# A change to a kernel

A Trainium2 kernel in raw Bass. Each change is traced through the code before it is run; then its result is given, and at the end why.

## The inputs

From the reference program:

~~~python
D_MODEL = 1024
BATCH = 1
SEQ = 256
DEPTH = 1
DEC_BATCH = 8
DEC_SEQ = 1
PAST_LEN = 2048
PAGE_SIZE = 128
A_WIDTH = D_MODEL // 2
A_HEADS = 8
A_HEAD_DIM = A_WIDTH // A_HEADS
B_WIDTH = D_MODEL - A_WIDTH
B_GROUPS = 8
MIX_WIDTH = A_WIDTH + B_WIDTH
IN_WIDTH = 2 * A_WIDTH + 3 * B_WIDTH
CHUNK = 128
CONV_W = 3
N_MEM = 256
X_HEADS = 4
X_HEAD_DIM = D_MODEL // X_HEADS
N_EXPERTS = 32
TOP_K = 4
D_EXPERT = D_MODEL
SWIGLU_LIMIT = 7.0
SWIGLU_ALPHA = 1.702
MOE_BLOCK = 128
EPS = 1e-5
kernel_name = "hybrid_spatialgate_shortconv_memxattn_moe_step"
_drawn_inputs = setup_inputs
def setup_inputs(seed: int = 0) -> dict:
    key = jax.random.key(seed)
    ks = jax.random.split(key, 32)
    f32 = jnp.float32
    nrm = lambda k, shape, s: jax.random.normal(k, shape, f32) * s
    gain = lambda k, shape: 1.0 + 0.05 * jax.random.normal(k, shape, f32)
    return {
        "x_prompt": nrm(ks[0], (BATCH, SEQ, D_MODEL), 1.0),
        "x_sample": nrm(ks[1], (DEC_BATCH, DEC_SEQ, D_MODEL), 1.0),
        "mem_prompt": nrm(ks[2], (BATCH, N_MEM, D_MODEL), 1.0),
        "cache_mem_k": nrm(ks[3], (DEPTH, DEC_BATCH, N_MEM, X_HEADS, X_HEAD_DIM), 1.0),
        "cache_mem_v": nrm(ks[4], (DEPTH, DEC_BATCH, N_MEM, X_HEADS, X_HEAD_DIM), 1.0),
        "state_conv": nrm(ks[5], (DEPTH, DEC_BATCH, CONV_W - 1, B_WIDTH), 1.0),
        "g_mix": gain(ks[6], (DEPTH, D_MODEL)),
        "w_in": nrm(ks[7], (DEPTH, D_MODEL, IN_WIDTH), D_MODEL ** -0.5),
        "g_v": gain(ks[8], (DEPTH, A_HEADS, A_HEAD_DIM)),
        "w_spatial": nrm(ks[9], (DEPTH, A_HEADS, CHUNK, CHUNK), CHUNK ** -0.5),
        "b_spatial": gain(ks[10], (DEPTH, A_HEADS, CHUNK)),
        "w_conv": nrm(ks[11], (DEPTH, CONV_W, B_WIDTH), CONV_W ** -0.5),
        "w_out": nrm(ks[12], (DEPTH, MIX_WIDTH, D_MODEL), MIX_WIDTH ** -0.5),
        "g_xattn": gain(ks[13], (DEPTH, D_MODEL)),
        "g_mem": gain(ks[14], (DEPTH, D_MODEL)),
        "w_q": nrm(ks[15], (DEPTH, D_MODEL, D_MODEL), D_MODEL ** -0.5),
        "w_k": nrm(ks[16], (DEPTH, D_MODEL, D_MODEL), D_MODEL ** -0.5),
        "w_v": nrm(ks[17], (DEPTH, D_MODEL, D_MODEL), D_MODEL ** -0.5),
        "w_xo": nrm(ks[18], (DEPTH, D_MODEL, D_MODEL), D_MODEL ** -0.5),
        "g_moe": gain(ks[19], (DEPTH, D_MODEL)),
        "w_router": nrm(ks[20], (DEPTH, D_MODEL, N_EXPERTS), D_MODEL ** -0.5),
        "b_router": nrm(ks[21], (DEPTH, N_EXPERTS), 0.01),
        "w_gate_up": nrm(ks[22], (DEPTH, N_EXPERTS, D_MODEL, 2 * D_EXPERT), D_MODEL ** -0.5),
        "b_gate_up": nrm(ks[23], (DEPTH, N_EXPERTS, 2 * D_EXPERT), 0.02),
        "w_down": nrm(ks[24], (DEPTH, N_EXPERTS, D_EXPERT, D_MODEL), D_EXPERT ** -0.5),
        "b_down": nrm(ks[25], (DEPTH, N_EXPERTS, D_MODEL), 0.02),
        "g_final": gain(ks[26], (D_MODEL,)),
    }
def setup_inputs(seed=0):
    import zlib
    import numpy as np
    out = dict(_drawn_inputs(seed))
    spreads = {}
    factors = {'g_xattn': 4.064, 'b_gate_up': 6.075, 'b_down': 7.036, 'b_router': 3.082}
    for name, (base, spread) in spreads.items():
        noise = np.random.default_rng([zlib.crc32(name.encode()), seed]).standard_normal(out[name].shape)
        drawn = base * np.exp(spread * noise) if base else spread * noise
        out[name] = __import__('jax').numpy.asarray(drawn.astype(out[name].dtype))
    for name, factor in factors.items():
        out[name] = (out[name] * factor).astype(out[name].dtype)
    return out
~~~

## The kernel

This version passes the check below. Parts that the changes do not touch are left out, as marked.

~~~python
from contextlib import ExitStack
import numpy as np
import concourse.bass as bass
from concourse import mybir
from concourse.alu_op_type import AluOpType as ALU
ACT = mybir.ActivationFunctionType
F32 = mybir.dt.float32
I32 = mybir.dt.int32
AX = mybir.AxisListType
P = 128
D = 1024
KT = D // P
NP_ = 256
NS = 8
T = NP_ + NS
TT = 3
NMEM = 256
HEADS = 4
NE = 32
TOPK = 4
SLOTS = 64
RING = 12
SLOT = 2048
UNITS = 6
RING_UNITS = 8
STEP_AT = [4, 10, 16, 22]
ROWS_GU = 2
ROWS_DN = 4
EPS = 1e-5
LIMIT = 7.0
ALPHA = 1.702
PARAM_WIDTH = [("g_mix", 8), ("g_xattn", 8), ("g_mem", 8), ("g_moe", 8), ("g_final", 8), ("g_v", 4),
               ("w_conv", 12), ("w00", 4), ("state", 64), ("b_sp", 512), ("router", 256), ("b_router", 32),
               ("b_gu", 512)]
PARAM_AT = {}
# ... lines 36 to 39 left out
NPARAM = _at
NGAIN = PARAM_AT["g_v"][0]
IN_CHUNKS = [2, 3, 0, 1, 4, 5, 8, 9, 6, 7]
FRONT_CHUNKS = ([("w_k", c) for c in range(4)] + [("w_v", c) for c in range(4)]
# ... lines 44 to 46 left out
NF = len(FRONT_CHUNKS)
CHUNK_AT = {key: n for n, key in enumerate(FRONT_CHUNKS)}
FIRST_PARTS = [(0, 2), (2, 4)]
GROUPS = ([("k", 0), ("k", 1), ("k", 2), "mem_ssq"] + [("k", m) for m in range(3, 8)]
# ... lines 51 to 60 left out
G = {name: n for n, name in enumerate(GROUPS)}
NG = len(GROUPS)
CONSTS = 10
LOGITS = NE + 8
NO_LOGIT = 1e30
FIRST_BANK = 6
HALVED = 14
LAST_PARTS = [(0, 2, 0, 1024), (2, 4, 0, 1024), (4, 6, 0, 1024), (6, 8, 0, 512), (6, 8, 512, 1024)]
ARENA = 23280
KEPT = 3 * D
LAST_BANKS = (5, 1)
FINAL_BANKS = (0, 2, 3, 6, 7, 4, 5, 1)
SCALED_EARLY = (0, 1, 2, 5)
SCALED_LATE = (3, 4, 6, 7)
def build(nc, x_t, mem_t, w_k, w_v, w_in, w_out, w_q, w_xo, kc, vc, w_gu, w_dn, params, ws_t,
# ... lines 76 to 78 left out
    with ExitStack() as ctx:
        def sb(name, shape, dt=F32):
            return ctx.enter_context(nc.sbuf_tensor(name, shape, dt))
        def sem(name):
            return ctx.enter_context(nc.semaphore(name))
        ring = sb("ring", [P, RING, SLOT])
        resid = sb("resid", [P, KT, T])
        par = sb("par", [P, NPARAM])
        ones = sb("ones", [P, P])
        ident = sb("ident", [P, P])
        before = sb("before", [P, P])
# ... lines 90 to 99 left out
        rstd = sb("rstd", [P, 2, T])
# ... lines 101 to 104 left out
        def view(at, *shape):
            n = int(np.prod(shape))
            v = arena[:, at:at + n]
            if len(shape) == 2:
                v = v.rearrange("p (a b) -> p a b", a=shape[0])
            elif len(shape) == 3:
                v = v.rearrange("p (a b c) -> p a b c", a=shape[0], b=shape[1])
            elif len(shape) == 4:
                v = v.rearrange("p (a b c d) -> p a b c d", a=shape[0], b=shape[1], c=shape[2])
            return v
# ... lines 115 to 190 left out
        ps = ctx.enter_context(nc.psum_tensor("ps", [P, 8, 512], F32))
        def bank(name):
            return ps[:, G[name] % 8, :]
        def par_of(name):
            a, b = PARAM_AT[name]
            return par[:, a:b]
# ... lines 197 to 214 left out
        y_stored = sem("y_stored")
# ... lines 216 to 266 left out
        t_read = sem("t_read")
        g_ready = sem("g_ready")
        u_ready = sem("u_ready")
        ug_ready = sem("ug_ready")
        sig_ready = sem("sig_ready")
        hid_ready = sem("hid_ready")
        d_done = sem("d_done")
        y_left = sem("y_left")
        y_right = sem("y_right")
        side_filled = sem("side_filled")
        side_copied = sem("side_copied")
        c_filled = sem("c_filled")
        c_added = sem("c_added")
        final_ssq = sem("final_ssq")
        y_done = sem("y_done")
        rstd_spread = sem("rstd_spread")
        early_scaled = sem("early_scaled")
        late_scaled = sem("late_scaled")
        ga_filled = sem("ga_filled")
        ga_copied = sem("ga_copied")
        half_used = sem("half_used")
        kept_in = sem("kept_in")
        half_landed = [sem(f"half_landed{n}") for n in range(RING_UNITS)]
        first_copied = sem("first_copied")
        left_done = sem("left_done")
        last_landed = [sem(f"last_landed{n}") for n in range(len(LAST_PARTS))]
        free_slot = NF % RING
        scaled = ring[:, free_slot:free_slot + 2, :].rearrange("p a n -> p (a n)")[:, 0:KT * T].rearrange(
            "p (k t) -> p k t", k=KT)
        block = ctx.enter_context(nc.Block())
        def front_free(eng, n):
            kind, c = FRONT_CHUNKS[n]
            if kind == "kc" and c < NS - 1:
                eng.wait_ge(kc_used, c + 1)
            elif kind == "vc" and c < NS - 1:
                eng.wait_ge(vc_used, c + 1)
            else:
                last = {"w_k": ("k", 2 * c + 1), "w_v": ("v", c, 1), "w_in": ("in", 2 * c + 1),
                        "w_out": ("out", 2 * c + 1), "w_q": ("q", 2 * c + 1), "w_xo": ("xo", 2 * c + 1),
                        "kc": "sS", "vc": "oS"}[kind]
                eng.wait_ge(grp, G[last] + 1)
        def unit_buffer(n):
            if n < 2:
                return arena[:, unit_at[n]:unit_at[n] + 2 * SLOT]
            s = (NF + 2 * (n - 2)) % RING
            return ring[:, s:s + 2, :].rearrange("p a n -> p (a n)")
        def columns(t, first):
            pairs = t[:].rearrange("p a (q c) -> p a q c", c=2)
            return pairs[:, :, bass.ds(first, 1), :].rearrange("p a q c -> p a (q c)")
        def hot(t):
            return t[:].rearrange("p a (e s) -> p a e s", e=2)
        @block.sync
        def _(sp):
            def last_rows():
                return w_gu[NE - 3, KT - 2:KT].rearrange("k p n -> (k p) n").rearrange("(p j) n -> p (j n)", j=ROWS_GU)
            for part, (k, k_end) in enumerate(FIRST_PARTS):
                sp.dma_start(mem_raw[:, k:k_end, :], mem_t[:, k:k_end, :]).then_inc(mem_in[part], 16)
                sp.dma_start(ring[:, 0, 256 * k:256 * k_end], w_k[0, :, 256 * k:256 * k_end]).then_inc(
                    part_landed[part], 16)
            half = 256 * KT // 2
            sp.dma_start(ring[:, 1, 0:half], w_k[1, :, 0:half]).then_inc(part_landed[2], 16)
            sp.dma_start(mem_raw[:, KT // 2:, :], mem_t[:, KT // 2:, :]).then_inc(mem_in[2], 16)
            for n in range(2):
                sp.dma_start(ring[:, n, half:], w_k[n, :, half:]).then_inc(landed[n], 16)
            for n, (kind, c) in enumerate(FRONT_CHUNKS):
                if n == 2:
                    sp.dma_start(resid[:], x_t).then_inc(x_in, 16)
                if n < 2:
                    continue
                if (kind, c) == ("kc", 0):
                    sp.dma_start(kept[:], last_rows()[:, 2 * SLOT - KEPT:]).then_inc(kept_in, 16)
                if n >= RING:
                    front_free(sp, n - RING)
                sp.dma_start(ring[:, n % RING, :], front_dram[kind][c]).then_inc(landed[n % RING], 16)
            def gate_up(expert, number, u):
                n = number % RING_UNITS
                rows = w_gu[bass.ds(expert, 1), 2 * u:2 * u + 2].rearrange("a k p n -> (a k p) n")
                src = rows.rearrange("(p j) n -> p (j n)", j=ROWS_GU)
                sp.dma_start(unit_buffer(n), src).then_inc(unit_landed[n], 16)
            def down_rows(expert, u):
                rows = w_dn[bass.ds(expert, 1), 4 * u:4 * u + 4].rearrange("a k p n -> (a k p) n")
                return rows.rearrange("(p j) n -> p (j n)", j=ROWS_DN)
            def down(expert, number, u):
                n = number % RING_UNITS
                sp.dma_start(unit_buffer(n), down_rows(expert, u)).then_inc(unit_landed[n], 16)
            def first_units(n):
                if n == 0:
                    sp.wait_ge(grp, G["sS"] + 1)
                    sp.wait_ge(mix_stored, 48)
                elif n == 1:
                    sp.wait_ge(grp, G[("o", 7)] + 1)
                    sp.wait_ge(kv_stored, 32)
                else:
                    front_free(sp, NF - RING + 2 * (n - 2))
                    front_free(sp, NF - RING + 2 * (n - 2) + 1)
                gate_up(n // 4, n, n % 4)
            def unit_free(e, n):
                if n == 0:
                    sp.wait_ge(w_used, e * 4 - 1)
                elif n == 1:
                    sp.wait_ge(d_done, e - 1)
                elif n == 5:
                    sp.wait_ge(gu_done, e + 1)
                else:
                    sp.wait_ge(w_used, e * 4 + n - 2)
            def step(e, i, expert, next_expert, units=range(UNITS)):
                for n in units:
                    unit_free(e, n)
                    if n < 4:
                        gate_up(next_expert, STEP_AT[i] + n, n)
                    else:
                        down(expert, STEP_AT[i] + n, n - 4)
            for n in (0, 2, 3, 4, 5, 1, 6, 7):
                first_units(n)
            def rows_of(number):
                e, u = divmod(number - RING_UNITS, UNITS)
                if u < 2:
                    return down_rows(e, u)
                rows = w_gu[e + 2, 2 * (u - 2):2 * (u - 2) + 2].rearrange("k p n -> (k p) n")
                return rows.rearrange("(p j) n -> p (j n)", j=ROWS_GU)
# ... lines 387 to 418 left out
            unit_free(last_step, 3)
            n = (STEP_AT[0] + 3) % RING_UNITS
            sp.dma_start(unit_buffer(n)[:, 0:2 * SLOT - KEPT], last_rows()[:, 0:2 * SLOT - KEPT]).then_inc(unit_landed[n], 16)
            step(last_step, 0, NE - 4, NE - 3, range(4, UNITS))
            for i in range(1, 3):
                step(last_step + i, i, NE - 4 + i, NE - 3 + i)
            for part, (k, k_end, c, c_end) in enumerate(LAST_PARTS):
                if k == 0:
                    sp.wait_ge(w_used, turns * 16 + 11)
                elif k == 4:
                    sp.wait_ge(d_done, turns * 4 + 2)
                u = k // 4
                by_row = [v.rearrange("p (k n) -> p k n", n=D)[:, k % 4:k % 4 + k_end - k, c:c_end]
                          for v in (unit_buffer((STEP_AT[3] + u) % RING_UNITS), down_rows(NE - 1, u))]
                sp.dma_start(by_row[0], by_row[1]).then_inc(last_landed[part], 16)
            for m in (0, 4):
                sp.wait_ge(y_done, m // 2 + 1)
                sp.dma_start(y_t[:, m:m + 2, :], resid[:, m:m + 2, :]).then_inc(y_stored, 16)
            sp.wait_ge(y_done, 4)
            sp.dma_start(y_t[:, 6, :], resid[:, 6, :]).then_inc(y_stored, 16)
            sp.wait_ge(y_stored, 16 * 5)
            sp.wait_ge(kv_stored, 32)
            sp.wait_ge(mix_stored, 48)
        @block.gpsimd
        def _(pool):
            counts = {}
            def step(ins, s=pool_step):
                counts[s.name] = counts.get(s.name, 0) + 1
                ins.then_inc(s, 1)
                pool.wait_ge(s, counts[s.name])
            step(nc.gpsimd.memset(eps[:], EPS), const_ready)
            step(nc.gpsimd.memset(ssum[:, T:], 0.0), const_ready)
            step(nc.gpsimd.memset(ones[:], 1.0), const_ready)
            step(nc.gpsimd.memset(ident[:], 0.0))
            step(nc.gpsimd.memset(blocks[:], 0.0))
            step(nc.gpsimd.affine_select(out=ident[:], in_=ident[:], compare_op=ALU.not_equal, fill=1.0, base=0,
                                    pattern=[[-1, P]], channel_multiplier=1), const_ready)
            step(nc.gpsimd.affine_select(out=before[:], in_=ones[:], compare_op=ALU.is_gt, fill=0.0, base=0,
# ... lines 457 to 464 left out
            step(nc.gpsimd.memset(zp[:, :, 0:2], 0.0), z_zero)
            pool.wait_ge(ws_in, 16)
            step(nc.gpsimd.affine_select(out=ws[:], in_=ws[:], compare_op=ALU.is_ge, fill=0.0, base=0,
                                    pattern=[[0, 8], [1, P]], channel_multiplier=-1), ws_masked)
            pool.wait_ge(grp, G[("v", 3, 1)] + 1)
            step(nc.gpsimd.memset(q_diag[:], 0.0), qd_zero)
            pool.wait_ge(sum_ready, 3)
            step(nc.gpsimd.memset(p_diag[:], 0.0), pd_zero)
            pool.wait_ge(grp, G[("out", 7)] + 1)
            pool.wait_ge(grp, G[("pT", 3)] + 1)
            pool.wait_ge(grp, G["oST"] + 1)
            pool.wait_ge(mix_stored, 48)
            step(nc.gpsimd.memset(lT, 0.0), lt_zero)
            step(nc.gpsimd.memset(top8[:, 2, :], NO_LOGIT), top_filled)
            step(nc.gpsimd.memset(top4[:, :, TOPK:], NO_LOGIT), top_filled)
            step(nc.gpsimd.memset(logits[:, :, NE:], NO_LOGIT), top_filled)
            pool.wait_ge(sum_ready, 4)
            step(nc.gpsimd.memset(h_tok[2][:], 0.0), late_zero)
            step(nc.gpsimd.memset(g_hot[:, 1, :], 0.0), late_zero)
            pool.wait_ge(grp, G[("xo", 7)] + 1)
            step(nc.gpsimd.memset(y_hot[:, 1, :], 0.0), late_zero)
            def build_w(first, number):
                nc.gpsimd.tensor_tensor(hot(w_hot), hot(p_hot), columns(gate, first).unsqueeze(3).to_broadcast([P, TT, 2, SLOTS]),
                                        ALU.mult).then_inc(w_built, 1)
                pool.wait_ge(w_built, number)
                nc.gpsimd.tensor_tensor(columns(rank, first), columns(rank, first),
                                        sixty4[:].unsqueeze(1).to_broadcast([P, TT, 2]), ALU.subtract).then_inc(rank_cut, 1)
                pool.wait_ge(rank_cut, number)
            pool.wait_ge(gate_ready, 1)
            pool.wait_ge(p_built, 1)
            build_w(0, 1)
            pool.wait_ge(ga_filled, 4)
            pool.wait_ge(iters_ready, 2)
            end = pool.value_load(iters[0:1, 0:1], min_val=8, max_val=40)
            with pool.Fori(0, end) as it:
                for part in range(2):
                    pair = it * 2 + part
                    first = (pair + 1) & 15
                    pool.wait_ge(side_filled, pair * 3 + 1 + 1)
                    pool.wait_ge(p_built, pair + 2)
                    build_w(first, pair + 2)
        @block.scalar
        def _(act):
            for credit in (gu_copied, y_left, side_copied):
                act.sem_inc(credit, 1)
            act.dma_start(par[:, 0:NGAIN], params[:, 0:NGAIN]).then_inc(gains_in, 16)
            def emptied_by(name):
                act.wait_ge(emptied, G[name] + 1)
            def root(name, v, mean_of=D):
                act.wait_ge(grp, G[name] + 1)
                ins = nc.scalar.activation(v, bank(name)[:, 0:v.shape[-1]], ACT.Sqrt, bias=eps[:], scale=1.0 / mean_of)
                ins.then_inc(std_ready, 1)
            for half in range(2):
                if half == 0:
                    act.wait_ge(mem_in[0], 16)
                act.wait_ge(mem_in[1 + half], 16)
                nc.scalar.activation(sq[:, 4 * half:4 * half + 4, 0:NMEM], mem_raw[:, 4 * half:4 * half + 4, :],
                                     ACT.Square).then_inc(sq_ready, 1)
            act.wait_ge(const_ready, CONSTS)
            root("mem_ssq", rstd[:, 0, 0:NMEM + 2])
            act.wait_ge(x_in, 16)
            act.wait_ge(sum_ready, 1)
            nc.scalar.activation(sq[:], resid[:], ACT.Square).then_inc(sq_ready, 1)
            act.dma_start(par[:, NGAIN:], params[:, NGAIN:]).then_inc(par_in, 16)
            act.dma_start(ws[:], ws_t).then_inc(ws_in, 16)
# ... lines 530 to 557 left out
            for m in range(KT):
                emptied_by(("out", m))
                nc.scalar.activation(sq[:, m, :], resid[:, m, :], ACT.Square).then_inc(sq_ready, 1)
            root("ssq1", rstd[:, 0, :])
            nc.scalar.activation(warm[:], eps[:], ACT.Exp)
# ... lines 563 to 575 left out
            for m in range(KT):
                emptied_by(("xo", m))
                nc.scalar.activation(sq[:, m, :], resid[:, m, :], ACT.Square).then_inc(sq_ready, 1)
            act.wait_ge(lt_zero, 1)
            act.wait_ge(grp, G["lg"] + 1)
            nc.scalar.activation(lT[:, 0:T], bank("lg")[:, 0:T], ACT.Copy).then_inc(emptied, 1)
            root("ssq2", rstd_tok[:])
            act.wait_ge(mix_stored, 48)
            act.wait_ge(rstd_ready, 4)
            for n in range(6):
# ... lines 586 to 589 left out
                nc.scalar.activation(h_tok[n // 2][0:rows, 512 * (n % 2):512 * (n % 2) + 512], bank(("htok", n))[0:rows],
                                     ACT.Copy, scale=rstd_tok[0:rows, n // 2:n // 2 + 1]).then_inc(tok_copied, 1)
            act.wait_ge(ex_in, 1)
            nc.scalar.activation(ex[:], ex[:], ACT.Exp).then_inc(ex_out, 1)
# ... lines 594 to 599 left out
            def copy_gate_up():
                nc.scalar.activation(gu_sb.rearrange("p (a b) -> p a b", a=2), ps[:, 0:2, :], ACT.Copy).then_inc(gu_copied, 1)
            def copy_gathered(tile, half):
                nc.scalar.activation(xg[tile][:, 4 * half:4 * half + 4, :], ps[:, 5, :].rearrange("p (a b) -> p a b", a=4),
                                     ACT.Copy).then_inc(side_copied, 1)
            def sigmoid(e):
                act.wait_ge(g_ready, e + 1)
                nc.scalar.activation(sig[:], tb[:, :, 0:SLOTS], ACT.Sigmoid, scale=ALPHA).then_inc(sig_ready, 1)
            def four_experts(it, final):
                for i in range(4):
                    e, pair, nxt = it * 4 + i, it * 2 + i // 2, 1 - i // 2
                    pos = pair * 3 + 2 * (i % 2)
                    if i % 2 == 0:
                        act.wait_ge(side_filled, pos + 2)
                        nc.scalar.activation(g_hot[:, i // 2, :], ps[:, 5, 0:T], ACT.Copy).then_inc(side_copied, 1)
                        pos = pos + 1
                    if i % 2 and not final or i == 1:
# ... lines 617 to 633 left out
                    if final and i == 3:
                        for part in range(2):
# ... lines 636 to 639 left out
                            nc.scalar.activation(y_hot[row:row + 64, 1, 512 * part:512 * part + 256],
                                                 ps[0:64, LAST_BANKS[part], 0:256], ACT.Copy).then_inc(y_left, 1)
                        continue
                    act.wait_ge(d_done, e + 1)
                    nc.scalar.activation(y_hot[row:row + 64, i // 2, 0:512], ps[0:64, 4, :], ACT.Copy).then_inc(y_left, 1)
            act.wait_ge(gu_done, 1)
            nc.scalar.activation(gu_sb.rearrange("p (a b) -> p a b", a=2), ps[:, FIRST_BANK:FIRST_BANK + 2, :],
                                 ACT.Copy).then_inc(first_copied, 1)
            with act.Fori(0, turns) as it:
                four_experts(it, False)
            four_experts(turns, True)
            nc.scalar.activation(warm[:], eps[:], ACT.Sqrt)
            for m in range(KT):
                act.wait_ge(c_added, end * 16 + m + 2)
                nc.scalar.activation(h_fm[:, m, :], resid[:, m, :], ACT.Square).then_inc(sq_ready, 1)
            act.wait_ge(final_ssq, 1)
            nc.scalar.activation(rstd[:, 0, 0:T // 4], ps[:, 0, 0:T // 4], ACT.Sqrt, bias=eps[:],
                                 scale=1.0 / D).then_inc(std_ready, 1)
            for m in SCALED_LATE:
                nc.scalar.activation(scaled[:, m, :], resid[:, m, :], ACT.Copy,
                                     scale=par_of("g_final")[:, m:m + 1]).then_inc(late_scaled, 1)
            act.wait_ge(y_done, 2)
            act.dma_start(y_t[:, 2:4, :], resid[:, 2:4, :]).then_inc(y_stored, 16)
            act.wait_ge(y_done, 5)
            act.dma_start(y_t[:, 7, :], resid[:, 7, :]).then_inc(y_stored, 16)
        @block.vector
        def _(dve):
            for credit in (t_read, c_added, y_right):
                dve.sem_inc(credit, 1)
            TTN, TS, STT = nc.vector.tensor_tensor, nc.vector.tensor_scalar, nc.vector.scalar_tensor_tensor
            copy = nc.vector.tensor_copy
            steps = [0]
            def link(ins):
                steps[0] += 1
                ins.then_inc(dve_step, 1)
                dve.wait_ge(dve_step, steps[0])
            def filled(name, width=512):
                dve.wait_ge(grp, G[name] + 1)
                return bank(name)[:, 0:width]
            def bc(v, axis, shape):
                return v.unsqueeze(axis).to_broadcast(shape)
            def add_squares(src, m, first_square):
                if m == 0:
                    return
                dve.wait_ge(sq_ready, first_square + m)
                a = src[:, 0, :] if m == 1 else ssum[:, 0:T]
                ins = TTN(ssum[:, 0:T], a, src[:, m, :], ALU.add)
                if m < KT - 1:
                    link(ins)
                else:
                    ins.then_inc(sum_ready, 1)
            def inverse(n, v):
                dve.wait_ge(std_ready, n)
                nc.vector.reciprocal(v, v).then_inc(rstd_ready, 1)
                dve.wait_ge(rstd_ready, n)
            def build_p(pair):
                slots = slot_no[:].unsqueeze(1).unsqueeze(1).to_broadcast([P, TT, 2, SLOTS])
                ranks = columns(rank, pair).unsqueeze(3).to_broadcast([P, TT, 2, SLOTS])
                TTN(hot(p_hot), slots, ranks, ALU.is_equal).then_inc(p_built, 1)
# ... lines 699 to 706 left out
            for k in range(KT):
                TS(h_fm[:, k, :], resid[:, k, :], par_of("g_mix")[:, k:k + 1], None, ALU.mult).then_inc(h_ready, 1)
            inverse(1, rstd[:, 0, 0:NMEM + 2])
            def mem_key(m):
                TTN(k_fm[:, m, :], filled(("k", m), NMEM), rstd[:, 0, 0:NMEM], ALU.mult).then_inc(emptied, 2 if m == 3 else 1)
            for m in range(5):
                mem_key(m)
# ... lines 714 to 724 left out
            copy(b_split[:], b_gu.rearrange("p e h (b q) -> p q (e h) b", q=ROWS_DN)).then_inc(bias_split, 1)
            TTN(router[:], router[:], bc(par_of("g_moe"), 2, [P, KT, NE]), ALU.mult).then_inc(router_ready, 1)
            def projected(m, n=1):
                TTN(proj[:, m, :], filled(("in", m), T), rstd[:, n, :], ALU.mult).then_inc(emptied, 1)
            for m in range(4, 8):
                projected(m)
# ... lines 731 to 753 left out
            for m in range(4):
                gated = conv[:, m, 0:NP_].rearrange("p (c t) -> p c t", c=2)
                TTN(gated, filled(("sg", m), NP_).rearrange("p (c t) -> p c t", c=2),
                    bc(b_sp[:, m, :], 1, [P, 2, P]), ALU.add).then_inc(emptied, 1)
                link(TS(conv[:, m, NP_:T], proj[:, 4 + m, NP_:T], w00[:, m:m + 1], b_sp[:, m, 0:1], ALU.mult, ALU.add))
                dve.wait_ge(emptied, G[("sg", m)] + 1)
# ... lines 760 to 776 left out
            for m in range(KT):
                TTN(resid[:, m, :], resid[:, m, :], filled(("out", m), T), ALU.add).then_inc(emptied, 1)
                dve.wait_ge(emptied, G[("out", m)] + 1)
                TS(h_fm[:, m, :], resid[:, m, :], par_of("g_xattn")[:, m:m + 1], None, ALU.mult).then_inc(h_ready, 1)
                if m:
                    add_squares(sq, m - 1, 4)
# ... lines 783 to 785 left out
            for m in range(KT):
                TTN(q_fm[:, m, :], filled(("q", m), T), rstd[:, 0, :], ALU.mult).then_inc(emptied, 2 if m == 1 else 1)
            dve.wait_ge(qd_zero, 1)
            dve.wait_ge(emptied, G[("q", 7)] + 1)
            diag = q_diag.rearrange("p k s c -> p k (s c)")[:, :, 0:(NS - 1) * 33 + 1:33]
            copy(diag, q_fm[:, :, NP_:T]).then_inc(qd_ready, 1)
            def normalise(n):
                dve.wait_ge(s_exp, n + 1)
                link(nc.vector.reciprocal(att_s[:, 2 * n:2 * n + 2], att_s[:, 2 * n:2 * n + 2]))
                for hh in range(2):
                    v = probs[:, n % 2, 2 * (n // 2) + hh, :]
                    TS(v, v, att_s[:, 2 * n + hh:2 * n + hh + 1], None, ALU.mult).then_inc(
                        emptied if hh else dve_step, 1)
                steps[0] += 1
# ... lines 800 to 809 left out
            def copy_probs(h):
                copy(probs_t[:, h, :, :], filled(("pT", h)).rearrange("p (m q) -> p m q", m=2)).then_inc(probs_copied, 1)
# ... lines 812 to 818 left out
            def attended(m):
                copy(o_fm[:, m, 0:NP_], filled(("o", m), NP_)).then_inc(emptied, 1)
# ... lines 821 to 884 left out
            def copy_quarter(n):
                dve.wait_ge(ga_filled, n + 1)
                ins = copy(xg[0][:, 2 * n:2 * n + 2, :], bank(("ga", n))[:, 0:256].rearrange("p (a b) -> p a b", a=2))
                ins.then_inc(ga_copied, 1)
# ... lines 889 to 894 left out
            link(nc.vector.reciprocal(gsum, gsum))
            TTN(gate[:], ex[:], bc(gsum, 2, [P, TT, NE]), ALU.mult).then_inc(gate_ready, 1)
            copy_quarter(1)
            copy_quarter(2)
# ... lines 899 to 901 left out
            def combine(n, m):
                dve.wait_ge(c_filled, n + 1)
                TTN(resid[:, m, :], resid[:, m, :], ps[:, 6 + m % 2, 0:T], ALU.add).then_inc(c_added, 1)
            dve.wait_ge(iters_ready, 2)
            end = dve.value_load(iters[0:1, 0:1], min_val=8, max_val=40)
            turns = dve.value_load(iters[0:1, 1:2], min_val=7, max_val=39)
            def swiglu(e, expert, buffer):
# ... lines 909 to 912 left out
                for h in range(2):
                    bias = b_tiles[:, :, bass.ds(expert, 1), h, :].rearrange("p m a b -> p (a b) m")
                    TTN(both[:, :, h, :].rearrange("p (b m) s -> p b m s", b=2),
                        turned[:, :, h, :].rearrange("p (b m) s -> p b m s", b=2),
                        bc(bias, 3, [P, 2, ROWS_DN, SLOTS]), ALU.add).then_inc(t_read, 1)
                    dve.wait_ge(t_read, e * 2 + 2 + h)
                    if h == 0:
# ... lines 920 to 928 left out
            def combine_rows(e, i, rows):
                if rows[0] == 0:
                    dve.wait_ge(c_added, e * 4 + 1)
                for r in rows:
                    combine(e * 4 + r, 4 * (i % 2) + r)
            def combine_last(m):
                if m == 0:
                    dve.wait_ge(c_added, end * 16 + 1)
                dve.wait_ge(c_filled, end * 16 + m + 1)
                TTN(resid[:, m, :], resid[:, m, :], ps[:, FINAL_BANKS[m], 0:T], ALU.add).then_inc(c_added, 1)
            def four_experts(it, final):
                for i in range(4):
# ... lines 941 to 955 left out
                    if final and i == 3:
                        for part in range(2):
# ... lines 958 to 961 left out
                            copy(y_hot[row:row + 64, 1, 512 * part + 256:512 * part + 512],
                                 ps[64:128, LAST_BANKS[part], 0:256]).then_inc(y_right, 1)
                            if part == 0:
                                combine_last(0)
                        continue
                    dve.wait_ge(d_done, e + 1)
                    copy(y_hot[row:row + 64, i // 2, 512:1024], ps[64:128, 4, :]).then_inc(y_right, 1)
            with dve.Fori(0, turns) as it:
                four_experts(it, False)
            four_experts(turns, True)
            for m in range(1, KT):
                combine_last(m)
            dve.wait_ge(c_added, end * 16 + 8 + 1)
            for m in SCALED_EARLY:
                if m == SCALED_EARLY[-1]:
                    inverse(5, rstd[:, 0, 0:T // 4])
                TS(scaled[:, m, :], resid[:, m, :], par_of("g_final")[:, m:m + 1], None, ALU.mult).then_inc(early_scaled, 1)
            dve.wait_ge(early_scaled, len(SCALED_EARLY))
            dve.wait_ge(rstd_spread, 1)
            for m, m_end in ((0, 2), (2, 4), (4, 6), (6, 7), (7, 8)):
                late = sum(n < m_end for n in SCALED_LATE)
                if late:
                    dve.wait_ge(late_scaled, late)
                TTN(resid[:, m:m_end, :].rearrange("p k (q t) -> p k q t", q=4),
                    scaled[:, m:m_end, :].rearrange("p k (q t) -> p k q t", q=4),
                    bc(ps[:, 1:5, 0:T // 4], 1, [P, m_end - m, 4, T // 4]), ALU.mult).then_inc(y_done, 1)
        @block.tensor
        def _(pe):
            for credit in (side_filled,):
                pe.sem_inc(credit, 1)
            mm, turn = nc.tensor.matmul, nc.tensor.transpose
            def keep_busy(b, n):
                for _ in range(n):
                    mm(b[:, 0:P], ones[:], ones[:], start=True, stop=True)
            def begin(name):
                if G[name] >= 8:
                    before_it = GROUPS[G[name] - 8]
                    if before_it[0] == "htok":
                        pe.wait_ge(tok_copied, before_it[1] + 1)
                    elif before_it[0] == "pT":
                        pe.wait_ge(probs_copied, before_it[1] + 1)
                    else:
                        pe.wait_ge(emptied, G[name] - 7)
                return bank(name)
            def chunk(key):
                n = CHUNK_AT[key]
                pe.wait_ge(landed[n % RING], 16 * (n // RING + 1))
                return ring[:, n % RING, :]
            def sum_squares(name, n, width, token_tiles=0):
                b = begin(name)
                pe.wait_ge(sum_ready, n)
                if width:
                    last = mm(b[:, 0:width], ones[:], ssum[:, 0:width], start=True, stop=True)
                for t in range(token_tiles):
                    last = mm(b[:, width + t:width + t + 1], ssum[:, P * t:P * t + P], ones[:, 0:1], start=True, stop=True)
                last.then_inc(grp, 1)
            def project(kind, m, source, c=None, ready=None):
                w = chunk((kind, m // 2)).rearrange("p (k n) -> p k n", k=KT)
                b = begin((kind if c is None else c, m))
                src = source(0)
                width = src.shape[-1]
                for k in range(KT):
                    if ready is not None and ready[1] + k >= 0:
                        pe.wait_ge(ready[0], ready[1] + k + 1)
                    last = mm(b[:, 0:width], w[:, k, P * (m % 2):P * (m % 2) + P], source(k),
                              start=(k == 0), stop=(k == KT - 1))
                last.then_inc(grp, 1)
# ... lines 1029 to 1031 left out
            def keys(m, k_first, k_end):
                for k in range(k_first, k_end):
                    pe.wait_ge(mem_ready, k + 1)
                    last = mm(bank(("k", m))[:, 0:NMEM], first_keys[:, m // 2, k, P * (m % 2):P * (m % 2) + P],
                              mem[:, k, :], start=(k == 0), stop=(k == KT - 1))
                return last
# ... lines 1038 to 1063 left out
            def gained(k):
                return h_fm[:, k, :]
            for m in (4, 5, 6, 7, 0, 1, 2, 3):
                project("w_in", m, gained, "in")
            for m in range(4):
                b = begin(("vssq", m))
                pe.wait_ge(v_sq, m + 1)
                mm(b[:, 0:T], blocks[:], sq[:, m, :], start=True, stop=True).then_inc(grp, 1)
            for m in range(8, 12):
                project("w_in", m, gained, "in")
# ... lines 1074 to 1093 left out
            def mixed(k):
                return proj[:, k if k < 4 else 8 + k, :]
# ... lines 1096 to 1129 left out
            def attend(m):
                b = begin(("o", m))
                pe.wait_ge(probs_copied, m // 2 + 1)
                for mt in range(2):
                    last = mm(b[:, 0:NP_], v_mem[:, mt, P * m:P * m + P], probs_t[:, m // 2, mt, :],
                              start=(mt == 0), stop=(mt == 1))
                last.then_inc(grp, 1)
# ... lines 1137 to 1180 left out
            def to_tokens(n):
                b = begin(("htok", n))
                width = P if n < 4 else NS
                pe.wait_ge(h_ready, 2 * KT + (8 if n % 2 else 4))
                for f in range(4):
                    pair = b[0:width, 2 * P * (f // 2):2 * P * (f // 2) + 2 * P]
                    by_row = pair.rearrange("t (j h i) -> t h i j", j=ROWS_GU, h=2)[:, f % 2]
                    last = turn(by_row,
                                h_fm[:, 4 * (n % 2) + f, P * (n // 2):P * (n // 2) + width], ident[:])
                last.then_inc(grp, 1)
# ... lines 1191 to 1212 left out
            def gather(b, n, parts=range(4), begun=False):
                for at, part in enumerate(parts):
                    first = 512 * n + P * part
                    for t in range(TT):
                        if begun and part == 0:
                            pe.wait_ge(p_built if t == 2 else first_p, 1 if t == 2 else t + 1)
                        last = mm(b[:, P * at:P * at + P], h_tok[t][:, first:first + P], p_hot[:, t, :],
                                  start=(t == 0), stop=(t == TT - 1))
                return last
            pe.wait_ge(late_zero, 3)
            pe.wait_ge(tok_copied, 6)
            def gather_quarter(n):
                return gather(begin(("ga", n)), n // 2, range(2 * (n % 2), 2 * (n % 2) + 2), begun=(n == 0))
            gather_quarter(0).then_inc(ga_filled, 1)
            keep_busy(begin(("ga", 1)), 3)
            def combine(n, r, m, pair):
                if r == 0:
                    pe.wait_ge(c_added, n + 1)
                elif r >= 2:
                    pe.wait_ge(c_added, n + r - 1 + 1)
                mm(ps[:, 6 + m % 2, 0:T], y_hot[:, pair, P * m:P * m + P], g_hot[:, pair, :],
                   start=True, stop=True).then_inc(c_filled, 1)
            def combine_last(m):
                if m == 0:
                    pe.wait_ge(c_added, end * 16 + 1)
                pe.wait_ge(y_left, end * 4 + (1 if m < 4 else 2))
                if m >= 2:
                    pe.wait_ge(y_right, end * 4 + (1 if m < 6 else 2))
                mm(ps[:, FINAL_BANKS[m], 0:T], y_hot[:, 1, P * m:P * m + P], g_hot[:, 1, :],
                   start=True, stop=True).then_inc(c_filled, 1)
            def gate_up_unit(w, u, tile, half, bank=0, in_ring=2 * SLOT):
                for k in (2 * u, 2 * u + 1):
                    for n in range(2):
                        for h in range(2):
                            at = SLOT * (k % 2) + D * h + 512 * n
                            rows = w[:, at:at + 512] if at < in_ring else kept[:, at - in_ring:at - in_ring + 512]
                            last = mm(ps[64 * h:64 * h + 64, bank + n, :], tile[:, k, SLOTS * half:SLOTS * half + SLOTS],
                                      rows, start=(k == 0), stop=(k == KT - 1))
                    yield last
            def turn_gate_up(e):
                pe.wait_ge(first_copied, 1)
                pe.wait_ge(gu_copied, e + 1)
                pe.wait_ge(t_read, e * 2 + 1)
                for f in range(KT):
                    first = P * ROWS_DN * (f // ROWS_DN) + f % ROWS_DN
                    last = turn(ps[:, 2 + f // 4, P * (f % 4):P * (f % 4) + P],
                                gu_sb[:, first:first + ROWS_DN * (P - 1) + 1:ROWS_DN], ident[:])
                last.then_inc(t_done, 1)
            def turn_gates():
                b = begin("gT")
                pe.wait_ge(gate_ready, 1)
                for t in range(TT):
                    last = turn(b[0:NE, P * t:P * t + P], gate[:, t, :], ident[:])
                last.then_inc(grp, 4)
# ... lines 1267 to 1282 left out
            def four_experts(it, final):
                for i in range(4):
                    e, twin = it * 4 + i, it * 2 + i // 2
                    def unit(n):
                        number = STEP_AT[i] + n
                        if RING_UNITS <= number < RING_UNITS + HALVED:
                            pe.wait_ge(half_landed[number % RING_UNITS], 16 * (number // RING_UNITS))
                        pe.wait_ge(unit_landed[number % RING_UNITS], it * 48 + 16 * (number // RING_UNITS + 1))
                        return unit_buffer(number % RING_UNITS)
# ... lines 1292 to 1302 left out
                    def gather_half():
                        pe.wait_ge(side_copied, pos + 1)
                        pe.wait_ge(p_built, twin + 2)
                        gather(ps[:, 5, :], i % 2).then_inc(side_filled, 1)
                    def combine_two(e, i, r):
                        if i % 2 == 0 and r == 0:
                            pe.wait_ge(y_left, e + 1)
                            pe.wait_ge(y_right, e + 1)
                        for n in (r, r + 1):
                            combine(e * 4, n, 4 * (i % 2) + n, 1 - i // 2)
# ... lines 1313 to 1341 left out
                        def last_rows(k, w, at, c):
                            for h in range(2):
                                first = D * at + 512 * c + 256 * h
                                last = mm(ps[64 * h:64 * h + 64, LAST_BANKS[c], 0:256], hid[1][:, k, :], w[:, first:first + 256],
                                          start=(k == 0), stop=(k == KT - 1))
                            return last
# ... lines 1348 to 1373 left out
                        if u == 0 and i % 2 == 0:
                            if early:
                                combine_two(e + 1, i + 1, 2)
                            else:
                                gather_half()
            with pe.Fori(0, turns) as it:
                four_experts(it, False)
            four_experts(turns, True)
            for m in range(1, KT):
                combine_last(m)
            width = T // 4
            for m in range(KT):
                pe.wait_ge(sq_ready, 20 + m)
                for q in range(4):
                    last = mm(ps[32 * q:32 * q + 32, 0, 0:width], ones[:, 0:32], h_fm[:, m, width * q:width * q + width],
                              start=(m == 0), stop=(m == KT - 1), tile_position=(0, 32 * q))
            last.then_inc(final_ssq, 1)
            pe.wait_ge(rstd_ready, 5)
            for q in range(4):
                last = mm(ps[:, 1 + q, 0:width], ones[32 * q:32 * q + 1, :],
                          rstd[32 * q:32 * q + 1, 0, 0:width], start=True, stop=True, tile_position=(32 * q, 0))
            last.then_inc(rstd_spread, 1)
def feature_major(a):
    return np.ascontiguousarray(a.reshape(a.shape[0], -1, P).transpose(2, 1, 0))
def weight_chunks(w):
    k, n = w.shape[0] // P, w.shape[1] // 256
    return np.ascontiguousarray(w.reshape(k, P, n, 256).transpose(2, 1, 0, 3)).reshape(n, P, k * 256)
def kernel(**inputs):
    import concourse.bacc as bacc
    from concourse.bass_utils import run_bass_kernel_spmd
    a = {k: np.asarray(v) for k, v in inputs.items()}
    vec = lambda v: v.reshape(-1, P).T
    heads = lambda v: np.repeat(v, 64, axis=0)
    small = {
        "g_mix": vec(a["g_mix"]), "g_xattn": vec(a["g_xattn"]), "g_mem": vec(a["g_mem"]), "g_moe": vec(a["g_moe"]),
        "g_final": vec(a["g_final"]), "g_v": vec(a["g_v"]), "w_conv": vec(a["w_conv"]),
        "w00": vec(heads(a["w_spatial"][0, :, 0, 0])),
        "state": a["state_conv"][0].reshape(NS, 2, 4, P).transpose(3, 2, 1, 0).reshape(P, 64),
        "b_sp": heads(a["b_spatial"][0]).reshape(4, P, P).transpose(1, 0, 2).reshape(P, 512),
        "b_gu": a["b_gate_up"][0].reshape(NE, 16, P).transpose(2, 0, 1).reshape(P, 512),
# ... lines 1414 to 1433 left out
    for name, v in arrays.items():
        given[f"in_{name}"] = np.ascontiguousarray(v)
        args.append(nc.dram_tensor(f"in_{name}", v.shape, F32, kind="ExternalInput").ap())
    for name, shape in outs.items():
        args.append(nc.dram_tensor(f"out_{name}", shape, F32, kind="ExternalOutput").ap())
# ... lines 1439 to 1450 left out
~~~

## The check

Each version is built for the chip and then run in the instruction-level simulator with its race detector on. The run must end, and the outputs must be finite and agree with the reference within bounds. A version can fail by a data race, a semaphore race, a deadlock, NaN or inf, wrong values, a read of memory that it has not written, or a refusal by the build. The simulator fills memory that was never written with NaN and refuses most reads of bytes that still belong to an earlier tile. The race detector takes semaphore waits and drains, with what follows from them, as order. Queue order serves between TensorE's matmuls and transposes, except in the row-tile case below; on another engine it does not order a compute instruction's write after an earlier compute instruction's read, whatever the distance. It also counts as data races, when nothing orders them, two engines on one PSUM bank and 32-partition quadrant, reads included; two matmuls from different row tiles of one tiling mode into one bank and quadrant; and two Pool instructions in which different Q7 cores both read or both write the same 16 partitions, the cores being counted from each operand's start partition. A wait on an engine's compute instruction covers its earlier compute instructions. Most reads of SBUF or PSUM bytes last written under another tensor's name are refused, padding included.

## Change 1, to the kernel above

~~~diff
--- before.py
+++ after.py
@@ -282,6 +282,8 @@
         rstd_spread = sem("rstd_spread")
         early_scaled = sem("early_scaled")
         late_scaled = sem("late_scaled")
+        y_more = sem("y_more")
+        spread_copied = sem("spread_copied")
         ga_filled = sem("ga_filled")
         ga_copied = sem("ga_copied")
         half_used = sem("half_used")
@@ -293,6 +295,8 @@
         free_slot = NF % RING
         scaled = ring[:, free_slot:free_slot + 2, :].rearrange("p a n -> p (a n)")[:, 0:KT * T].rearrange(
             "p (k t) -> p k t", k=KT)
+        spread = ring[:, free_slot:free_slot + 2, :].rearrange("p a n -> p (a n)")[:, KT * T:KT * T + T].rearrange(
+            "p (q t) -> p q t", q=4)
         block = ctx.enter_context(nc.Block())
         def front_free(eng, n):
             kind, c = FRONT_CHUNKS[n]
@@ -434,8 +438,6 @@
             for m in (0, 4):
                 sp.wait_ge(y_done, m // 2 + 1)
                 sp.dma_start(y_t[:, m:m + 2, :], resid[:, m:m + 2, :]).then_inc(y_stored, 16)
-            sp.wait_ge(y_done, 4)
-            sp.dma_start(y_t[:, 6, :], resid[:, 6, :]).then_inc(y_stored, 16)
             sp.wait_ge(y_stored, 16 * 5)
             sp.wait_ge(kv_stored, 32)
             sp.wait_ge(mix_stored, 48)
@@ -503,6 +505,13 @@
                     pool.wait_ge(side_filled, pair * 3 + 1 + 1)
                     pool.wait_ge(p_built, pair + 2)
                     build_w(first, pair + 2)
+            for m in (6, 7):
+                pool.wait_ge(late_scaled, SCALED_LATE.index(m) + 1)
+                if m == 6:
+                    pool.wait_ge(spread_copied, 1)
+                nc.gpsimd.tensor_tensor(resid[:, m, :].rearrange("p (q t) -> p q t", q=4),
+                                        scaled[:, m, :].rearrange("p (q t) -> p q t", q=4),
+                                        spread, ALU.mult).then_inc(y_more, 1)
         @block.scalar
         def _(act):
             for credit in (gu_copied, y_left, side_copied):
@@ -656,11 +665,16 @@
             nc.scalar.activation(rstd[:, 0, 0:T // 4], ps[:, 0, 0:T // 4], ACT.Sqrt, bias=eps[:],
                                  scale=1.0 / D).then_inc(std_ready, 1)
             for m in SCALED_LATE:
+                if m == SCALED_LATE[-1]:
+                    act.wait_ge(rstd_spread, 2)
+                    nc.scalar.activation(spread, ps[:, 4:8, 0:T // 4], ACT.Copy).then_inc(spread_copied, 1)
                 nc.scalar.activation(scaled[:, m, :], resid[:, m, :], ACT.Copy,
                                      scale=par_of("g_final")[:, m:m + 1]).then_inc(late_scaled, 1)
+            act.wait_ge(y_more, 1)
+            act.dma_start(y_t[:, 6, :], resid[:, 6, :]).then_inc(y_stored, 16)
             act.wait_ge(y_done, 2)
             act.dma_start(y_t[:, 2:4, :], resid[:, 2:4, :]).then_inc(y_stored, 16)
-            act.wait_ge(y_done, 5)
+            act.wait_ge(y_more, 2)
             act.dma_start(y_t[:, 7, :], resid[:, 7, :]).then_inc(y_stored, 16)
         @block.vector
         def _(dve):
@@ -978,13 +992,13 @@
                 TS(scaled[:, m, :], resid[:, m, :], par_of("g_final")[:, m:m + 1], None, ALU.mult).then_inc(early_scaled, 1)
             dve.wait_ge(early_scaled, len(SCALED_EARLY))
             dve.wait_ge(rstd_spread, 1)
-            for m, m_end in ((0, 2), (2, 4), (4, 6), (6, 7), (7, 8)):
+            for m, m_end in ((0, 2), (2, 4), (4, 6)):
                 late = sum(n < m_end for n in SCALED_LATE)
                 if late:
                     dve.wait_ge(late_scaled, late)
                 TTN(resid[:, m:m_end, :].rearrange("p k (q t) -> p k q t", q=4),
                     scaled[:, m:m_end, :].rearrange("p k (q t) -> p k q t", q=4),
-                    bc(ps[:, 1:5, 0:T // 4], 1, [P, m_end - m, 4, T // 4]), ALU.mult).then_inc(y_done, 1)
+                    bc(ps[:, 0:4, 0:T // 4], 1, [P, m_end - m, 4, T // 4]), ALU.mult).then_inc(y_done, 1)
         @block.tensor
         def _(pe):
             for credit in (side_filled,):
@@ -1389,10 +1403,11 @@
                               start=(m == 0), stop=(m == KT - 1), tile_position=(0, 32 * q))
             last.then_inc(final_ssq, 1)
             pe.wait_ge(rstd_ready, 5)
-            for q in range(4):
-                last = mm(ps[:, 1 + q, 0:width], ones[32 * q:32 * q + 1, :],
-                          rstd[32 * q:32 * q + 1, 0, 0:width], start=True, stop=True, tile_position=(32 * q, 0))
-            last.then_inc(rstd_spread, 1)
+            for first_bank in (0, 4):
+                for q in range(4):
+                    last = mm(ps[:, first_bank + q, 0:width], ones[32 * q:32 * q + 1, :],
+                              rstd[32 * q:32 * q + 1, 0, 0:width], start=True, stop=True, tile_position=(32 * q, 0))
+                last.then_inc(rstd_spread, 1)
 def feature_major(a):
     return np.ascontiguousarray(a.reshape(a.shape[0], -1, P).transpose(2, 1, 0))
 def weight_chunks(w):
~~~

### Trace

1. The diff in its order.
- New semaphores `y_more` and `spread_copied`.
- New view `spread`: two ring slots at `free_slot`, columns KT*T to KT*T+T, shaped [P, 4, 66].
- SP loses `wait_ge(y_done, 4)` and the store of `resid[:, 6]`.
- Pool gains, after its Fori, two multiplies into `resid[:, 6]` and `resid[:, 7]`, incrementing `y_more`.
- ACT gains, before scaling m=7, a wait for `rstd_spread` 2 and a copy of banks 4..7 into `spread`. It also gains the store of 6, and its store of 7 now waits for `y_more` 2.
- DVE drops the trips (6,7) and (7,8), and reads banks 0..3 instead of 1..4.
- PE writes the broadcast twice, to banks 0..3 and then 4..7, with two increments of `rstd_spread`.

2. Extent of `spread`. T = 264, so KT*T = 2112 and the view spans columns 2112..2375 of 2*2048 = 4096. `scaled` takes 0..2111, so the two are disjoint. 264 = 4*66, which matches `0:T // 4` of each bank. It is a view of `ring`, so no space is added and no other tensor's name is involved.

3. Who else uses those bytes? `unit_buffer(2)` has s = NF % RING = `free_slot`, so this is buffer 2, and columns past 2111 were not overwritten in the tail before. In the final group the numbers with remainder 2 are 10, 18 and 26. `step` for i = 0..2 covers at most 16+5 = 21. `LAST_PARTS` loads into (22+u) % 8 = 6 and 7. The last load into buffer 2 is therefore number 18, a gate/up unit of the last expert. PE waits for `unit_landed` before reading a unit, and those reads precede the final expert's down product. The ACT write to `spread` waits for `rstd_spread` 2, an increment from a later PE instruction, and a wait on an engine's compute instruction covers its earlier compute instructions. The reads and the DMA are both ordered ahead of the write. `four_experts` is partly left out, but the numbers printed in `step` suffice for the loads.

4. Bank 0 is now a broadcast target. Could PE overwrite it while ACT still reads the sum of squares? ACT's `activation(rstd[:, 0, 0:T // 4], ps[:, 0, 0:T // 4], ACT.Sqrt...)` increments `std_ready`. DVE's `inverse(5, ...)` waits for 5 and increments `rstd_ready`, and PE waits for `rstd_ready` 5. The read is finished before the new write. The earlier sum matmuls into bank 0 are ordered too, through `final_ssq` to ACT and back along the same chain, so the change from column tiles to row tiles has a semaphore between.

5. Banks 4..7, and 1..3, against their last readers. FINAL_BANKS = (0,2,3,6,7,4,5,1), read by DVE in `combine_last`. For m=7 ACT waits for `c_added` end*16+9, then squares and increments `sq_ready`; PE waits for 20+7 = 27 before its last sum matmul. All eight DVE reads are complete by then. The ACT and DVE copies out of LAST_BANKS 5 and 1 are covered by PE's waits on `y_left` and `y_right` end*4+2 (m=6 gives the latter). Nothing is still reading.

6. Row tiles of the new matmuls. In the first group q=0..3 use rows 32q and banks 0,1,2,3; the second uses banks 4,5,6,7 with the same rows. No two row tiles meet in one bank. Each is a K=1 matmul with `start=True`, width 66 and output partitions 0..127, and the operands `ones` and `rstd` start at the same partition 32q. The Trainium skill says TensorE matmuls start and complete in program order, so increment 1 belongs to the end of bank 3 and increment 2 to the end of bank 7.

7. Concurrent PSUM access. DVE waits for `rstd_spread` 1 and reads banks 0..3 while PE may write 4..7: different banks. ACT waits for 2 and reads 4..7 while DVE may read 0..3: different banks. After group two PE writes nothing. Would DVE still touch a bank above 3? Its printed slice is `ps[:, 0:4, 0:T // 4]`, so it does not. The PSUM skill page makes even read against read in one bank a collision; the split between `0:4` and `4:8` avoids it.

8. Legality of operands. ACT reads PSUM [P,4,66] fp32 and writes SBUF of the same shape; the Advanced Engine Details page of the Trainium skill allows one instruction to read several PSUM banks. Pool's `tensor_tensor` takes `resid`, `scaled` and `spread`, all SBUF fp32, so the ban on Pool in PSUM is kept. That is what the ACT copy is for. All operands start at partition 0, so each Q7 core keeps to its own 16 partitions in both multiplies.

9. Pool's inputs. SCALED_LATE = (3,4,6,7). For m=6 the wait is `late_scaled` 2+1 = 3, met by ACT's third scaling, which wrote `scaled[:, 6]` and read `resid[:, 6]`. `spread_copied` 1 covers `spread`. For m=7 the wait is 4, the fourth scaling. The m=7 multiply has no fresh wait on `spread_copied`, but the sequencer already passed it. ACT's squares of `resid` precede these scalings, and DVE's last adds to rows 6 and 7 precede the squares by `c_added`. Reads and writes of `resid` are ordered before Pool's overwrite.

10. DVE trips: (0,2) late 0; (2,4) late 1; (4,6) late 2. `scaled` 0,1,2,5 are its own, covered by `early_scaled` 4; 3 and 4 come from ACT. Rows written are 0..5, disjoint from Pool's 6 and 7. The value is unchanged: bank q holds chunk q of the reciprocal root, and `spread[:, q]` holds bank 4+q, the same chunk.

11. Could ACT's new wait close a cycle? ACT does Sqrt, scales 3,4,6, then waits for `rstd_spread` 2. That needs PE, which needs `rstd_ready` 5, which needs only `std_ready` 5 from ACT, already issued. DVE's inverse waits for nothing late. Then ACT scales 7 and waits for `y_more` 1, which needs `late_scaled` 3 and `spread_copied` 1, both behind it. `y_done` 2 needs `late_scaled` 1. `y_more` 2 needs `late_scaled` 4. No cycle. Pool reaches the tail once its Fori ends, which depends on none of the new semaphores.

12. Counts. `y_done` now reaches 3. Waits are SP 1 and 3 (m=0, m=4) and ACT 2; waits for 4 and 5 are gone. `y_stored`: SP adds 2 stores, ACT 3, total 5*16 = 80, which is what SP waits for. The store of 6 waits for `y_more` 1 and that of 7 for 2. Can the second Pool increment come first? A core finishes its share of the first instruction before the second, so completion over all eight cores keeps order. Rows 0..1, 2..3, 4..5, 6 and 7 are each stored once.

13. Semaphore budget: two are added to a list partly left out, against the 256 on the core, of which some are reserved. No total can be formed, but the printed names are below it.

14. Weighing: no printed line yields a fault. The riskiest access is PE's reuse of bank 0 right after ACT's root, closed by `pe.wait_ge(rstd_ready, 5)`; next is Pool's read of `spread`, closed by `pool.wait_ge(spread_copied, 1)`. The forecast is a pass, with the remaining doubt in unseen lines.

Verdict before the run: it passes the check (chance of passing: 90 in 100).

### Result

The version passed the check. It also gave the right result on a Trainium2 chip.

## Why change 1 passed

A near version failed with a data race:

~~~text
PsumBankConflict: PSUM bank conflict (core 0): Activation READ(ps) and the earlier DVE READ(ps) both use PSUM bank 1, partitions 0-31, and nothing orders them: the earlier instruction is DVE instruction #632 and engine Activation is only synchronized with DVE instructions through #630.
Prior Instruction I-2442 : DVE TensorTensor wait:S[rstd_spread]>=1 out=[dt.float32@resid_set:[[2112, 128], [1, 528]]] in=[dt.float32@ring_set+20480:[[24576, 128], [1, 528]], dt.float32@ps_set+512:[[4096, 128], [0, 2], [512, 4], [1, 66]]] op=AluOpType.mult  update:S[y_done]++1
[cut]
~~~

From that version to this one:

~~~diff
--- before.py
+++ after.py
@@ -667,6 +667,6 @@
             for m in SCALED_LATE:
                 if m == SCALED_LATE[-1]:
-                    act.wait_ge(rstd_spread, 1)
-                    nc.scalar.activation(spread, ps[:, 1:5, 0:T // 4], ACT.Copy).then_inc(spread_copied, 1)
+                    act.wait_ge(rstd_spread, 2)
+                    nc.scalar.activation(spread, ps[:, 4:8, 0:T // 4], ACT.Copy).then_inc(spread_copied, 1)
                 nc.scalar.activation(scaled[:, m, :], resid[:, m, :], ACT.Copy,
                                      scale=par_of("g_final")[:, m:m + 1]).then_inc(late_scaled, 1)
@@ -999,5 +999,5 @@
                 TTN(resid[:, m:m_end, :].rearrange("p k (q t) -> p k q t", q=4),
                     scaled[:, m:m_end, :].rearrange("p k (q t) -> p k q t", q=4),
-                    bc(ps[:, 1:5, 0:T // 4], 1, [P, m_end - m, 4, T // 4]), ALU.mult).then_inc(y_done, 1)
+                    bc(ps[:, 0:4, 0:T // 4], 1, [P, m_end - m, 4, T // 4]), ALU.mult).then_inc(y_done, 1)
         @block.tensor
         def _(pe):
@@ -1404,8 +1404,9 @@
             last.then_inc(final_ssq, 1)
             pe.wait_ge(rstd_ready, 5)
-            for q in range(4):
-                last = mm(ps[:, 1 + q, 0:width], ones[32 * q:32 * q + 1, :],
-                          rstd[32 * q:32 * q + 1, 0, 0:width], start=True, stop=True, tile_position=(32 * q, 0))
-            last.then_inc(rstd_spread, 1)
+            for first_bank in (0, 4):
+                for q in range(4):
+                    last = mm(ps[:, first_bank + q, 0:width], ones[32 * q:32 * q + 1, :],
+                              rstd[32 * q:32 * q + 1, 0, 0:width], start=True, stop=True, tile_position=(32 * q, 0))
+                last.then_inc(rstd_spread, 1)
 def feature_major(a):
     return np.ascontiguousarray(a.reshape(a.shape[0], -1, P).transpose(2, 1, 0))
~~~

The easiest place to break was the new ACT read of the broadcast reciprocal root in PSUM. DVE multiplies straight out of PSUM at the same time, and no semaphore orders the ACT copy against those reads.

The passing version keeps them apart by bank. PE writes the four matmuls twice, `for first_bank in (0, 4)`. DVE reads `ps[:, 0:4, 0:T // 4]`, and ACT waits for `rstd_spread` 2 and reads `ps[:, 4:8, 0:T // 4]`. PE's second group writes banks 4 to 7, which DVE does not read after `rstd_spread` 1.

In the near version both engines read `ps[:, 1:5, 0:T // 4]` after `rstd_spread` 1. The message names that pair in bank 1, partitions 0-31: an Activation READ and DVE TensorTensor I-2442, whose operand is `ps_set+512` and whose update is `y_done`. ACT was synchronized with DVE only through #630, and I-2442 is #632. The rule comes from the check and from the PSUM skill page: two engines on one bank and quadrant collide, reads included.

Reusing bank 0 is safe because ACT's root read of it reaches PE through `std_ready`, DVE's `inverse(5, ...)` and `pe.wait_ge(rstd_ready, 5)`.

The trace in hindsight. The forecast was right. Step 7 decided it: banks 0..3 for DVE against 4..7 for ACT, reads against reads included.

In step 9, "`late_scaled` 2+1 = 3, met by ACT's third scaling" holds, and so does the order of DVE's last adds, ACT's squares and the scalings.

Step 3 rested partly on `four_experts`, partly left out, for PE's last reads of buffer 2; step 13 formed no total. The simulator result settles both doubts for this check, and the reported correct chip run agrees.

To carry over. When a second engine is given a read of PSUM that another engine is already reading, check that the two are ordered or use different banks or quadrants, since read against read also collides. If the data is duplicated to separate them, check the last readers of the added banks.
